# A change to a kernel

A Trainium2 kernel in raw Bass. Each change is traced through the code before it is run; then its result is given, and at the end why.

## The inputs

From the reference program:

~~~python
D_MODEL = 2048
BATCH = 1
SEQ = 256
DEPTH = 2
HEAD_DIM = 128
ROPE_THETA = 10000.0
NORM_EPS = 1e-6
A_HEADS = 8
A_WIDTH = A_HEADS * HEAD_DIM
DIL_CONFIGS = ((128, 1), (512, 4), (2048, 16))
B_HEADS = 4
B_VDIM = 2 * HEAD_DIM
B_WIDTH = B_HEADS * B_VDIM
Q_BLOCK = 128
C_HEADS = D_MODEL // HEAD_DIM
C_WIDTH = C_HEADS * HEAD_DIM
MOBA_BLOCK = 256
MOBA_TOPK = 3
MOBA_Q_CHUNK = 16
AB_IN = 3 * A_WIDTH + 3 * B_WIDTH + (A_WIDTH + B_WIDTH)
C_IN = 4 * C_WIDTH
N_AB = (DEPTH + 1) // 2
N_C = DEPTH // 2
DEPTH_2 = 1
GRID_W = 64
CTX_LEN = 256
EPS = 1e-6
D_SGU = D_MODEL // 4
SGU_HEADS = 4
SGU_HD = D_SGU // SGU_HEADS
SGU_CHUNK = 128
D_MLSTM = D_MODEL // 2
MLSTM_HEADS = 4
MLSTM_HD = D_MLSTM // MLSTM_HEADS
MLSTM_CHUNK = 128
QK_CONV = 3
D_POOL = D_MODEL // 4
POOL_WINDOWS = (2, 4, 8, 16)
POOL_GC = D_POOL // len(POOL_WINDOWS)
N_GATES = 2 * 2 * MLSTM_HEADS
OFF_U = 0
OFF_V = OFF_U + D_SGU
OFF_P = OFF_V + D_SGU
OFF_Q = OFF_P + D_POOL
OFF_O = OFF_Q + D_MLSTM
def setup_inputs(seed=0):
    out = dict(first_inputs(seed))
    for name, value in second_inputs(seed + 1).items():
        if name != "x":
            out[name + "_2"] = value
    return out
def setup_inputs(seed=0):
    import zlib
    import numpy as np
    out = dict(_drawn_inputs(seed))
    spreads = {}
    factors = {'norm_ab': 3.896,
     'subln_ab': 7.206,
     'norm_c': 8.0,
     'final_norm': 2.671,
     'ctx_2': 4.337,
     'c_ctx_2': 4.682,
     'ada_b_2': 2.958,
     'norm_mix_2': 4.111,
     'norm_ffn_2': 19.4,
     'sgu_norm_2': 8.0,
     'sgu_b_2': 4.645,
     'mlstm_norm_2': 41.325,
     'pool_scale_2': 3.379,
     'qk_conv_2': 3.021}
    for name, (base, spread) in spreads.items():
        noise = np.random.default_rng([zlib.crc32(name.encode()), seed]).standard_normal(out[name].shape)
        drawn = base * np.exp(spread * noise) if base else spread * noise
        out[name] = __import__('jax').numpy.asarray(drawn.astype(out[name].dtype))
    for name, factor in factors.items():
        out[name] = (out[name] * factor).astype(out[name].dtype)
    return out
~~~

## The kernel

This version passes the check below. Parts that the changes do not touch are left out, as marked.

~~~python
import math
from contextlib import ExitStack
import numpy as np
import concourse.bass as bass
from concourse import mybir
F32, F32R, BF16 = mybir.dt.float32, mybir.dt.float32r, mybir.dt.bfloat16
I32, U32 = mybir.dt.int32, mybir.dt.uint32
ALU, ACT, AX = mybir.AluOpType, mybir.ActivationFunctionType, mybir.AxisListType
P = 128
S = 256
T = S // P
D = 2048
K = D // P
HD = 128
EPS = 1e-6
NEG = -1e30
N = 512
# ... lines 18 to 21 left out
PRE = 4
GRID_W, WINDOWS = 64, (2, 4, 8, 16)
MH, MD = 4, 256
U_AT, V_AT, PL_AT, Q_AT, O_AT, K_AT, VM_AT, G_AT = 0, 512, 1024, 1536, 2560, 3584, 4608, 5632
PH, PK, NK = 8, 16, 128
# ... lines 27 to 49 left out
def window_tables():
    rows, cols = S // GRID_W, GRID_W
    both = []
    for w in WINDOWS:
        bound = lambda n: (np.clip(np.arange(n) - w // 2, 0, n), np.clip(np.arange(n) - w // 2 + w, 0, n))
        (rlo, rhi), (clo, chi) = bound(rows), bound(cols)
        r, c = np.arange(S) // cols, np.arange(S) % cols
# ... lines 57 to 61 left out
def kernel_body(nc, A, out):
    ctx = ExitStack()
    with ctx:
# ... lines 65 to 67 left out
        XT_AT = X_AT + 16384
        RAW_AT = XT_AT + 32768
        WS_AT = RAW_AT + 32768
# ... lines 71 to 80 left out
        def sem(name):
            return ctx.enter_context(nc.semaphore(name))
        h = at("h", [P, T, 4 * D], H_AT)
        h_r = at("h_r", [P, T, 4 * D], H_AT, F32R)
        x = at("x", [P, T, D], X_AT)
        xt_hi = at("xt_hi", [P, K, S], XT_AT, F32R)
        xt_lo = at("xt_lo", [P, K, S], XT_AT + 16384, F32R)
        raw = at("raw", [P, RAW, KC, N], RAW_AT)
        w_hi = at("w_hi", [P, WS, N], WS_AT, F32R)
        w_lo = at("w_lo", [P, WS, N], WS_AT + 8192, F32R)
        ada_ring = at("ada_ring", [P, 2, D], RAW_AT + 16384)
        xn = at("xn", [P, T, D], WS_AT)
        eye = const("eye_sb", [P, P])
        ones = const("ones", [P, P])
        small = const("small", [P, 64])
# ... lines 96 to 106 left out
        m_row = [const(f"m_row{i}", [P, D]) for i in range(2)]
# ... lines 108 to 123 left out
        row_w = at("row_w", [P, D], m_row1_at)
        ctx_raw = at("ctx_raw", [P, T, D], XT_AT)
        ctx_xn = at("ctx_xn", [P, T, D], XT_AT + 16384)
        xc_hi, xc_lo = (at(n, [P, K, S], H_AT + 16384 + i * 32768, F32R) for i, n in enumerate(("xc_hi", "xc_lo")))
        xn2 = at("xn2", [P, T, D], RAW_AT + 16384)
# ... lines 129 to 146 left out
        acc = [at(f"acc{i}", [P, D], WS_AT + 16384 + i * 8192) for i in range(2)] + [at(f"acc{i + 2}", [P, D], m_row1_at - 8192 + i * 8192) for i in range(2)]
# ... lines 148 to 175 left out
        junk = at("junk", [P, T, N], WS_AT + 28672)
        parts = at("parts", [P, T, 3, D], H_AT + 40960, BF16)
        rest = at("rest", [P, 2, 512], RAW_AT + 24576)
        hf_rows = nc.dram_tensor("hf_rows", (3, S, D), BF16, kind="Internal").ap()
        key_s = [at(f"key_s{t}", [P, 16, NK], H_AT + 8192 + t * 8192) for t in range(T)]
        key_tail = at("key_tail", [P, 4, NK], XT_AT)
        pq_t = [at(f"pq_t{i}", [P, T, 4, P], H_AT + 24576 + i * 4096) for i in range(2)]
        less = [at(f"less{t}", [P, 4, NK], o) for t, o in ((0, WS_AT + 16384), (1, XT_AT + 26624))]
# ... lines 184 to 198 left out
        keys = at("keys", [P, 2, NK], RAW_AT + 31744)
# ... lines 200 to 211 left out
        row_ring = const("row_ring", [P, 2, D], BF16)
# ... lines 213 to 215 left out
        u_ring = at("u_ring", [P, 4, D], WS_AT)
        placed_w = [at(f"placed_w{t}", [P, NK, P], o) for t, o in ((0, H_AT), (1, XT_AT))]
        v_raw = [at(f"v_raw{i}", [P, D], o) for i, o in enumerate((WS_AT + 16384, WS_AT + 24576, first_const, first_const + 8192))]
# ... lines 219 to 222 left out
        xe = [at(f"xe{t}", [P, D], XT_AT + t * 8192) for t in range(T)]
        last_w = at("last_w", [P, D], XT_AT + 16384)
        gated = at("gated", [P, T, N], H_AT)
        bank = ctx.enter_context(nc.psum_tensor("bank", [P, 8, 512], F32))
        x_landed = [sem(f"x_landed{i}") for i in range(4)]
# ... lines 228 to 234 stand in the diff
        chunk_multiplied = sem("chunk_multiplied")
        ada_landed = [sem(f"ada_landed{i}") for i in range(2)]
        ada_used = sem("ada_used")
        evacuated = sem("evacuated")
        norm_step, act_step = sem("norm_step"), sem("act_step")
        blocks_turned, hi_written, lo_written = sem("blocks_turned"), sem("hi_written"), sem("lo_written")
        second_ready = sem("second_ready")
        roped, qk_turned, qk_copied, scored, shifted = sem("roped"), sem("qk_turned"), sem("qk_copied"), sem("scored"), sem("shifted")
        exped, weighed, p_turned, p_copied, mixed, mix_taken = (sem(n) for n in ("exped", "weighed", "p_turned", "p_copied", "mixed", "mix_taken"))
        names = """silu_done acc_summed row_taken gates_multiplied ml_a ml_row ml_exp conv_turned convolved conv_silu conv_scaled
# ... lines 245 to 256 stand in the diff
        block = ctx.enter_context(nc.Block())
        plan = {}
        chunks = tiles = 0
        for name, n in (("ab_in", 16), ("ab_out", 4), ("c_in", 16), ("c_out", 4)):
            plan[name] = dict(n=n, c0=chunks, t0=tiles)
            chunks += n * Q
            tiles += n
        weights = {"ab_in": A["w_in_ab"][0], "ab_out": A["w_out_ab"][0], "c_in": A["w_in_c"][0], "c_out": A["w_out_c"][0]}
        for name, n, first in (("ctx", 4, K_AT), ("lat", 11, 0), ("mix_out", 4, 0), ("wq", 4, 0)):
            plan[name] = dict(n=n, c0=chunks, t0=tiles, **{"from": first})
            chunks += n * Q
            tiles += n + n % 2
        weights.update(ctx=A["w_in_2"][0], lat=A["w_in_2"][0], mix_out=A["w_out_2"][0], wq=A["peer_wq_2"][0])
# ... lines 270 to 280 stand in the diff
            w = weights[g["name"]].rearrange("(q k p) n -> q p k n", k=KC, p=P)
            def tile(n, dt):
                for q in range(Q):
                    c = g["c0"] + Q * n + q
                    sp.wait_ge(raw_used, KC * (c + 1))
                    sp.dma_start(raw[:, q % RAW, :, :], w[order[q]][:, :, dt(n)]).then_inc(w_landed[q % RAW], 16)
            with sp.Fori(0, g["n"]) as n:
                tile(n, lambda n: bass.ds(n * N + g.get("from", 0), N))
        def pairs_then_rest(eng, n, body, start=0):
            m = (n - start) // 2
            if m:
                with eng.Fori(0, m) as i:
# ... lines 293 to 296 left out
        def take_h(act, g, n, s):
            act.wait_ge(chunk_multiplied, PRE + g["c0"] * KC + K * (n + 1))
            act.sem_inc(passed, 1)
            for t in range(T):
                last = act.activation(h[:, t, bass.ds(n * N + g.get("to", 0), N)], bank[:, 2 * s + t, :], ACT.Copy)
            last.then_inc(evacuated, 1)
        def gemm_act(act, g, take=False):
# ... lines 304 to 314 left out
            if take:
                take_h(act, g, g["n"] - 1, (g["n"] - 1) % 2)
                if g["n"] % 2:
                    act.sem_inc(evacuated, 1)
# ... lines 319 to 349 left out
        def newton(dve, r, root, v, tmp):
            dve.reciprocal(r, root)
            dve.drain()
            dve.tensor_tensor(tmp, r, r, ALU.mult)
            dve.drain()
            dve.tensor_tensor(tmp, tmp, v, ALU.mult)
            dve.drain()
# ... lines 357 to 374 stand in the diff
        def x_turn_pe(pe, v, i):
            if v:
                pe.wait_ge(evacuated, PRE + plan["ab_out"]["t0"] + i // 2 + 1)
            else:
                pe.wait_ge(x_landed[i // 2], 16)
            if i >= 2:
# ... lines 381 to 410 left out
        def layer_norm_act(act, v, s):
# ... lines 412 to 418 left out
            if s == 6:
                if v:
                    act.wait_ge(evacuated, PRE + plan["ab_out"]["t0"] + 4)
                    act.activation(h[:, 1, 6144:6144 + D], x[:, 1, :], ACT.Square, accum_out=small[:, 1:2])
# ... lines 423 to 425 left out
                act.activation(h[:, 0, 6144:6144 + D], x[:, 0, :], ACT.Square, accum_out=small[:, 0:1]).then_inc(act_step, 1)
            if s == 13:
                act.wait_ge(norm_step, PRE + 3 * v + 1)
                act.activation(small[:, 4:4 + T], small[:, 2:2 + T], ACT.Sqrt).then_inc(act_step, 1)
            if s == K + WS:
                act.wait_ge(norm_step, PRE + 3 * v + 3)
        def layer_norm_dve(dve, v, s):
# ... lines 433 to 439 left out
            if v == 0 and s == 7:
                for i in range(4):
                    dve.wait_ge(x_landed[i], 16)
                dve.tensor_tensor_reduce(h[:, 1, 6144:6144 + D], x[:, 1, :], x[:, 1, :], 1.0, 0.0, ALU.mult, ALU.add, small[:, 1:2])
                dve.drain()
            if s == 10:
                dve.wait_ge(act_step, PRE + 2 * v + 1)
                dve.tensor_scalar(small[:, 2:2 + T], small[:, 0:T], 1.0 / D, EPS, ALU.mult, ALU.add).then_inc(norm_step, 1)
            if s == 15:
                dve.wait_ge(act_step, PRE + 2 * v + 2)
                newton(dve, small[:, 6:6 + T], small[:, 4:4 + T], small[:, 2:2 + T], small[:, 62:62 + T])
                dve.drain().then_inc(norm_step, 2)
# ... lines 452 to 473 left out
        def ada_pool(pool):
            w = A["ada_w_2"][0].rearrange("(k p) n -> k p n", p=P)
            def load(i, g, k):
                pool.wait_ge(ada_used, PRE + i - 1)
                pool.dma_start(ada_ring[:, i % 2, :], w[k, :, g * D:(g + 1) * D]).then_inc(ada_landed[i % 2], 16)
            pool.wait_ge(x_landed[3], 16)
            pool.dma_start(c_col[:, :, :], A["c_cols"]).then_inc(c_landed, 16)
            load(0, 0, 0)
            load(1, 0, 1)
            for dst, src in ((lam_in, "lam_ab"), (rope_cos, "rope_cos"), (rope_sin, "rope_sin"), (dil_neg, "dilated_neg"),
                             (dil_count, "dilated_count"), (cau_neg, "causal_neg"), (g_c, "norm_c"), (ada_bias, "ada_b_cols"),
                             (g_mix, "norm_mix_2"), (g_ffn, "norm_ffn_2"), (wg, "w_gates")):
                pool.dma_start(dst[:, :, :] if len(dst.shape) == 3 else dst[:, :], A[src]).then_inc(const_landed, 16)
            pool.dma_start(gate_b[:, :], A["b_gate_2"].partition_broadcast(P)).then_inc(const_landed, 16)
            pool.dma_start(subln[:, :], A["subln_ab"].rearrange("a n -> (a n)").partition_broadcast(P)).then_inc(const_landed, 16)
# ... lines 489 to 508 left out
        def modulate(dve, i, v, k, to, last=True):
# ... lines 510 to 547 left out
        def layer_sp(sp, L):
            g = L["into"]
            w = weights[g["name"]].rearrange("(q k p) n -> q p k n", k=KC, p=P)
            for n in range(16):
                at_ = L["groups"][n // 4][COLUMNS[n % 4]]
                for q in range(Q):
                    c = g["c0"] + Q * n + q
                    if L["name"] == "ab" and n == 0 and q < 4:
                        sp.dma_start(x[:, :, q * N:(q + 1) * N], A["x"][0].rearrange("(t p) d -> p t d", p=P)[:, :, q * N:(q + 1) * N]).then_inc(x_landed[q], 16)
                    sp.wait_ge(raw_used, KC * (c + 1))
                    sp.dma_start(raw[:, q % RAW, :, :], w[q][:, :, at_:at_ + N]).then_inc(w_landed[q % RAW], 16)
# ... lines 559 to 561 left out
            for i in range(4 * Q):
                n, kk = out_slot(KC * i)
                sp.wait_ge(raw_used, KC * (g["c0"] + i + 1))
                sp.dma_start(raw[:, i % RAW, :, :], w[(kk // KC + first) % Q][:, :, n * N:(n + 1) * N]).then_inc(w_landed[i % RAW], 16)
        def layer_act(act, L):
            g = L["into"]
            for s in range(256):
# ... lines 569 to 573 left out
                if L["name"] == "ab" and s == 2:
                    act.wait_ge(rows_cleared, 1)
                    act.dma_start(acc[2][0:1, :], A["ada_b_rows"][:, 0, :]).then_inc(bias_row_landed, 16)
# ... lines 577 to 600 left out
        def layer_pe(pe, L):
# ... lines 602 to 616 left out
            for s in range(64):
# ... lines 618 to 630 left out
                if n == 0 and kk % 2 == 0:
                    pe.wait_ge(y_low, L["p0"] + kk // 2 + 1)
                multiply_pe(pe, g, s, n, kk, y_block)
        def layer_dve(dve, L):
# ... lines 635 to 664 left out
            if not ab:
                dve.drain().then_inc(row_summed, 1)
            g = L["out"]
            for s in range(64):
# ... lines 669 to 676 left out
                if not ab:
                    if s in (16, 28):
                        sum_cols_dve(dve, (s - 16) // 12, 1)
                    if s == 28:
# ... lines 681 to 683 left out
                        last.then_inc(mod_ready, 1)
                    ctx_norm_dve(dve, s)
                split_lo_dve(dve, g, s)
                if ab and s == 6:
                    dve.wait_ge(bias_row_landed, 16)
# ... lines 689 to 752 left out
        def rope_dve(dve, L, p, c):
            pr = pair(L, p)
            src = h[:, :, pr[c]:pr[c] + 256].rearrange("p t (h d) -> p t h d", h=2)
# ... lines 756 to 765 left out
            dve.tensor_tensor(src, src, r, ALU.add).then_inc(roped, 1)
        def turn_qk_pe(pe, L, p):
# ... lines 768 to 770 left out
            if p % 2 == 0 and pr["n"]:
                pe.wait_ge(y_low, pr["n"])
# ... lines 773 to 837 left out
        def turn_p_pe(pe, L, p):
            pr = pair(L, p)
            pe.wait_ge(weighed, PRE + pr["n"] + 1)
            if p % 2:
                pe.wait_ge(y_low, pr["n"])
# ... lines 843 to 864 left out
        def square_act(act, L, p):
# ... lines 866 to 869 left out
            last.then_inc(mix_squared, 1)
        def vary_dve(dve, p):
            dve.wait_ge(mix_squared, p + 1)
            dve.tensor_scalar(stat[:, 22:24], stat[:, 20:22], 1.0 / 256, EPS, ALU.mult, ALU.add).then_inc(mix_varied, 1)
        def root_act(act, p):
            act.wait_ge(mix_varied, p + 1)
            act.activation(stat[:, 24:26], stat[:, 22:24], ACT.Sqrt).then_inc(mix_rooted, 1)
        def weigh_z_pool(pool, i):
            if LAYER["ab"]["groups"][i]["kind"] == "difference":
# ... lines 879 to 881 left out
                pool.tensor_tensor(z, z, wide(subln[:, :].unsqueeze(1).unsqueeze(1), [P, T, 2, 256]), ALU.mult).then_inc(z_weighed, 1)
        def out_dve(dve, L, p):
            pr = pair(L, p)
            if pr["kind"] == "difference":
                dve.wait_ge(mix_rooted, p + 1)
# ... lines 887 to 890 left out
                dve.wait_ge(z_weighed, p // 2 + 1)
# ... lines 892 to 902 left out
        def turn_y_pe(pe, L, p):
# ... lines 904 to 910 left out
            last.then_inc(y_turned, 1)
        def y_high_act(act, L, p):
            pr = pair(L, p)
            act.wait_ge(y_turned, pr["n"] + 1)
            act.activation(h_r[:, :, pr["q"]:pr["q"] + 256], bank[:, 4, :].rearrange("p (t n) -> p t n", t=T), ACT.Copy).then_inc(y_high, 1)
        def y_low_dve(dve, L, p):
            pr = pair(L, p)
            dve.wait_ge(y_high, pr["n"] + 1)
            dve.tensor_tensor(h_r[:, :, pr["k"]:pr["k"] + 256], bank[:, 4, :].rearrange("p (t n) -> p t n", t=T),
                              h_r[:, :, pr["q"]:pr["q"] + 256].bitcast(F32), ALU.subtract).then_inc(y_low, 1)
# ... lines 921 to 941 left out
        def sum_row_pe(pe, i):
            pe.wait_ge(bias_row_landed, 16 * (i - 1))
            pe.wait_ge(row_summed, i - 1)
            for c in range(4):
                last = pe.matmul(bank[:, 4 + c, :], ones[:, :], acc[i][:, c * 512:(c + 1) * 512], start=True, stop=True)
            last.then_inc(row_multiplied, 1)
        def take_row_act(act, i):
            act.wait_ge(row_multiplied, i + 1)
            act.activation(m_row[i][:, :].rearrange("p (c n) -> p c n", c=4), bank[:, 4:8, :], ACT.Copy).then_inc(row_taken, 1)
# ... lines 951 to 973 left out
        def square_first_act(act, src, spare):
            act.activation(spare[:, 0, :], src[:, 0, :], ACT.Square, accum_out=small[:, 0:1]).then_inc(act_step, 1)
        def square_second_dve(dve, u, src, spare):
            dve.tensor_tensor_reduce(spare[:, 1, :], src[:, 1, :], src[:, 1, :], 1.0, 0.0, ALU.mult, ALU.add, small[:, 1:2])
            dve.drain()
            dve.wait_ge(act_step, PRE + 2 * u + 1)
            dve.tensor_scalar(small[:, 2:2 + T], small[:, 0:T], 1.0 / D, EPS, ALU.mult, ALU.add).then_inc(norm_step, 1)
        def root_both_act(act, u):
            act.wait_ge(norm_step, PRE + 3 * u + 1)
            act.activation(small[:, 4:4 + T], small[:, 2:2 + T], ACT.Sqrt).then_inc(act_step, 1)
        def root_both_dve(dve, u):
            dve.wait_ge(act_step, PRE + 2 * u + 2)
            newton(dve, small[:, 6:6 + T], small[:, 4:4 + T], small[:, 2:2 + T], small[:, 62:62 + T])
            dve.drain().then_inc(norm_step, 2)
        def normalise_one_act(act, u, t, src, to):
            act.wait_ge(norm_step, PRE + 3 * u + 3)
            act.activation(to[:, t, :], src[:, t, :], ACT.Copy, scale=small[:, 6 + t:7 + t]).then_inc(second_ready, 1)
        def ctx_norm_act(act, s):
            if s == 5:
                act.dma_start(ctx_raw[:, :, :], A["ctx_2"][0].rearrange("(t p) d -> p t d", p=P)).then_inc(ctx_landed, 16)
# ... lines 994 to 998 left out
            if s == 28:
                act.dma_start(row_w[:, :], A["final_norm"].partition_broadcast(P)).then_inc(aux_landed, 16)
                for dst, src in ((flip, "flip"), (order_neg, "order_neg"), (conv_w, "qk_conv_2"), (sgu_b, "sgu_b_2")):
                    act.dma_start(dst[:, :] if len(dst.shape) == 2 else dst[:, :, :], A[src]).then_inc(ctx_landed, 16)
            if s in (29, 31):
                normalise_one_act(act, 2, (s - 29) // 2, ctx_raw, ctx_xn)
            if s == 34:
                act.wait_ge(mod_ready, 1)
# ... lines 1007 to 1243 left out
        def ctx_conv_dve(dve, i):
            src, dst = bank[:, 4 + i % 4, 0:S], conv_c[i % 2]
# ... lines 1246 to 1412 left out
        def conv_dve(dve, i):
            b = conv_blocks()[i][3]
            src, dst = bank[:, 4 + i % 4, 0:S], conv[i % 2]
# ... lines 1416 to 1494 left out
        def ml_start_pe(pe):
# ... lines 1496 to 1504 left out
            pe.wait_ge(cols_taken, 8)
            pe.wait_ge(coefs_taken, 2)
# ... lines 1507 to 1562 left out
        def unit_act(act, ci):
            us = units(ci)
            u0 = 8 * ci
            for j in range(10):
# ... lines 1567 to 1573 left out
                if ci and j >= 2:
# ... lines 1575 to 1578 left out
                    last = act.activation(square_y[j % 2][:, :], h[:, t, Q_AT + hh * MD:Q_AT + (hh + 1) * MD], ACT.Square,
                                          accum_out=small[:, 40 + 4 * t + hh:41 + 4 * t + hh])
# ... lines 1581 to 1617 left out
        def mixers_pe(pe):
            pe.wait_ge(evacuated, PRE + plan["lat"]["t0"] + 12)
            pe.wait_ge(aux_landed, 16 * 6)
# ... lines 1621 to 1652 left out
        def mix_turn_pe(pe, p):
# ... lines 1654 to 1656 left out
            if p >= 4:
                pe.wait_ge(lo_written, PRE + NG * 4 + p - 3)
                pe.wait_ge(y_ready, 2 * (p - 3))
# ... lines 1660 to 1683 left out
        def mix_gemm_dve(dve):
            g = plan["mix_out"]
            dve.wait_ge(out_square, 1)
            dve.tensor_scalar(small[:, 16:24], small[:, 40:48], 1.0 / MD, EPS, ALU.mult, ALU.add).then_inc(out_root, 1)
# ... lines 1688 to 1701 left out
            dve.drain().then_inc(row_summed, 1)
            dve.wait_ge(chunk_multiplied, PRE + g["c0"] * KC + K * 4)
            take_gated(dve, 3, 1)
        def norm_y_dve(dve):
# ... lines 1706 to 1708 left out
            for half in range(2):
                for t in range(T):
                    for hh in (2 * half, 2 * half + 1):
                        y, o = (h[:, t, a + hh * MD:a + (hh + 1) * MD] for a in (Q_AT, O_AT))
                        dve.scalar_tensor_tensor(y, y, small[:, 32 + 4 * t + hh:33 + 4 * t + hh], o, ALU.mult, ALU.mult).then_inc(y_ready, 1)
# ... lines 1714 to 1724 left out
        def mix_gemm_act(act):
            g = plan["mix_out"]
            act.wait_ge(out_root, 1)
            act.activation(small[:, 24:32], small[:, 16:24], ACT.Sqrt).then_inc(out_root, 1)
# ... lines 1729 to 1740 left out
            for dst, src in ((keys, "peer_keys_2"), (count16, "count16")):
                act.dma_start(dst[:, :] if len(dst.shape) == 2 else dst[:, :, :], A[src]).then_inc(keys_landed, 16)
            square_tile_act(act, 3)
        def square_tile_act(act, n):
# ... lines 1745 to 1748 left out
            if n == 3:
                last.then_inc(act_step, 1)
                act.wait_ge(norm_step, PRE + 16)
                act.activation(small[:, 4:4 + T], small[:, 2:2 + T], ACT.Sqrt).then_inc(act_step, 1)
        def ffn_rms_dve(dve):
            dve.wait_ge(act_step, PRE + 11)
            dve.tensor_reduce(small[:, 0:T], small[:, 16:24].rearrange("p (t n) -> p t n", t=T), AX.X, ALU.add)
            dve.drain()
            dve.tensor_scalar(small[:, 2:2 + T], small[:, 0:T], 1.0 / D, EPS, ALU.mult, ALU.add).then_inc(norm_step, 1)
            dve.wait_ge(act_step, PRE + 12)
# ... lines 1759 to 1762 left out
            last.then_inc(norm_step, 2)
        def ffn_turn_pe(pe, i):
            if i == 0:
                pe.wait_ge(norm_step, PRE + 18)
# ... lines 1767 to 1809 left out
        def store_parts_act(act):
# ... lines 1811 to 1813 left out
            act.dma_start(count128[:, :], A["count128"]).then_inc(keys_landed, 16)
# ... lines 1815 to 1941 left out
        def name_experts(dve, t):
# ... lines 1943 to 1967 left out
            dve.scalar_tensor_tensor(expert_f[:, t, :], side[:, t, 0, :], float(NK), side[:, t, 1, :], ALU.mult, ALU.add)
# ... lines 1969 to 1973 left out
        def gate_dve(dve, t):
            g3 = gate_f[:, t, :].rearrange("p (h k) -> p h k", h=PH)
            dve.wait_ge(gate_exped, t + 1)
            dve.tensor_reduce(gate_s[:, 8 * t:8 * t + 8], g3, AX.X, ALU.add)
# ... lines 1978 to 1982 left out
        def take_choice_dve(dve, t):
            o = slice(t * P, (t + 1) * P)
# ... lines 1985 to 1990 left out
            dve.drain().then_inc(idx_ready, 1)
# ... lines 1992 to 2024 left out
        TOK = 8
        PASSES = S // TOK
        def rows_slot(j):
            return row_ring[64 * (j % 2):64 * (j % 2) + 3, j // 2 % 2, :]
        def experts_pool(pool):
            half = PASSES // T
            def passes(i0):
                with pool.Fori(0, half) as i:
                    for b in range(2):
                        n0 = TOK * (i + i0) + 4 * b
                        pool.tensor_copy(idx4[b][:, :], idx[:, bass.ds(n0, 4)]).then_inc(indices_copied, 1)
                        pool.wait_ge(indices_copied, 2 * (i + i0) + b + 1)
                        pool.sem_inc(passed_pool, 1)
                        for j in range(4):
                            pool.wait_ge(halves_read, 2 * PRE + 2 * (n0 + j) - 6)
                            pool.sem_inc(passed_pool, 1)
                            pool.indirect_dma_start(u_ring[:, j, :], None, A["peer_u_2"][0],
                                                    bass.IndirectOffsetOnAxis(ap=idx4[b][:, j:j + 1], axis=0)).then_inc(u_landed[j], 16)
            pool.wait_ge(rings_free, 1)
            for t in range(T):
                pool.wait_ge(idx_ready, t + 1)
                passes(t * half)
        def experts_sp(sp):
            sp.wait_ge(hf_stored, 48)
            sp.wait_ge(rings_free, 1)
            with sp.Fori(0, PASSES) as i:
                for j in range(TOK):
                    sp.wait_ge(half_spread, 2 * PRE + 2 * (TOK * i + j) - 6)
                    sp.dma_start(rows_slot(j), hf_rows[:, bass.ds(TOK * i + j, 1), :].rearrange("a o d -> (a o) d")).then_inc(rows_landed[j % 4], 16)
        GATE_PASS, TURN_PASS = 13, 14
        def experts_pe(pe):
            def row(m, j):
                n = TOK * m + j
                pe.wait_ge(rows_landed[j % 4], 16 * (2 * m + j // 4 + 1))
                for hf in range(2):
                    pe.wait_ge(halves_read, 2 * PRE + 2 * n + hf - 1)
# ... lines 2061 to 2064 left out
                    last.then_inc(half_spread, 1)
            def place(m, j):
                n = TOK * m + j
                if j % 4 == 0:
                    pe.wait_ge(weights_taken, PRE + 2 * m + j // 4 - 1)
                pe.wait_ge(one_hot, PRE + n + 1)
                pe.matmul(bank[:, 4 + j // 4, (j % 4) * P:(j % 4 + 1) * P], hot_side1[:, j % 4, :], hot_side0[:, j % 4, :],
                          start=True, stop=True).then_inc(placed, 1)
# ... lines 2073 to 2082 left out
            with pe.Fori(0, PASSES - 1 - TURN_PASS) as i:
                tokens(i + TURN_PASS, TOK + 2)
            tokens(PASSES - 1, TOK)
        def experts_act(act):
            def take(g, t, b):
                act.wait_ge(placed, PRE + 4 * g + 4)
                act.sem_inc(passed, 1)
                act.activation(placed_w[t][:, :, bass.ds(4 * g - t * P, 4)], bank[:, 4 + b, :].rearrange("p (j c) -> p c j", j=4),
                               ACT.Copy).then_inc(weights_taken, 1)
            def mark(m, j):
                n = TOK * m + j
                at_ = bass.ds(n, 1)
                act.wait_ge(placed, PRE + n - 3)
                act.sem_inc(passed, 1)
# ... lines 2097 to 2101 left out
            def weigh(m, j):
                n = TOK * m + j
                act.wait_ge(halves_read, 2 * PRE + 2 * n + 2)
                act.activation(act_out[:, j:j + 1], act_in[:, j:j + 1], ACT.Gelu_apprx_tanh, bias=act_half[:, j:j + 1])
                act.drain()
                act.activation(hot_side0[:, j % 4, :], hot_side0[:, j % 4, :], ACT.Copy, scale=act_out[:, j:j + 1]).then_inc(one_hot, 1)
# ... lines 2108 to 2116 left out
            half = PASSES // T
            act.wait_ge(idx_ready, 1)
# ... lines 2119 to 2125 left out
            act.wait_ge(idx_ready, 2)
# ... lines 2127 to 2130 left out
            tokens(PASSES - 1, 1, 1, TOK)
            take(2 * PASSES - 1, T - 1, 1)
        def experts_dve(dve):
            def dot(m, j):
                n = TOK * m + j
                dve.wait_ge(u_landed[j % 4], 16 * (2 * m + j // 4 + 1))
                for hf in range(2):
                    u = u_ring[:, j % 4, hf * 1024:(hf + 1) * 1024]
                    dve.wait_ge(half_spread, 2 * PRE + 2 * n + hf + 1)
                    dve.tensor_tensor_reduce(u, u, bank[:, 2 * hf:2 * hf + 2, :].rearrange("p b n -> p (b n)"), 1.0, 0.0,
                                             ALU.mult, ALU.add, (act_in, act_half)[hf][:, j:j + 1]).then_inc(halves_read, 1)
            later = choose_later_dve(dve)
            half = PASSES // T
# ... lines 2144 to 2154 left out
            with dve.Fori(0, PASSES - half) as i:
                for j in range(TOK):
                    dot(i + half, j)
        def passes_of_blocks(eng, body):
            body(0, True)
            with eng.Fori(0, NK // 4 - 1) as i:
# ... lines 2161 to 2172 stand in the diff
            def four(m, first):
                for j in range(4):
                    b = 4 * m + j
                    act.wait_ge(values_multiplied, 2 * PRE + 4 * b - 4)
                    act.sem_inc(passed, 1)
                    for t in range(T):
                        last = act.activation(vw_hi[:, j % 2, t * P:(t + 1) * P], placed_w[t][:, bass.ds(b, 1), :].rearrange("p o n -> p (o n)"), ACT.Copy)
                    last.then_inc(vw_high, 1)
                    act.wait_ge(v_landed[j], 16 * (m + 1))
                    for c in range(4):
                        act.wait_ge(values_multiplied, 2 * PRE + 4 * b + c - 3)
                        act.activation(w_hi[:, c, :], v_raw[j][:, c * N:(c + 1) * N], ACT.Copy).then_inc(values_high, 1)
            passes_of_blocks(act, four)
        def values_dve(dve):
            def four(m, first):
                for j in range(4):
                    b = 4 * m + j
                    dve.wait_ge(vw_high, PRE + b + 1)
                    dve.sem_inc(passed, 1)
                    for t in range(T):
                        o = slice(t * P, (t + 1) * P)
                        last = dve.tensor_tensor(vw_lo[:, j % 2, o], placed_w[t][:, bass.ds(b, 1), :].rearrange("p o n -> p (o n)"),
                                                 vw_hi[:, j % 2, o].bitcast(F32), ALU.subtract)
                    last.then_inc(vw_low, 1)
                    for c in range(4):
# ... lines 2198 to 2210 stand in the diff
                    b = 4 * m + j
                    pe.wait_ge(vw_low, PRE + b + 1)
                    for c in range(4):
                        pe.wait_ge(values_split, PRE + 4 * b + c + 1)
                        for t in range(T):
                            o = bank[:, 4 * t + c, :]
# ... lines 2217 to 2220 left out
                        last.then_inc(values_multiplied, 1)
            passes_of_blocks(pe, four)
        def pe_program(pe):
            pe.sem_inc(chunk_multiplied, PRE)
            for s_ in (blocks_turned, qk_turned, scored, p_turned, mixed, placed):
                pe.sem_inc(s_, PRE)
            for s_ in (half_spread, values_multiplied):
                pe.sem_inc(s_, 2 * PRE)
# ... lines 2229 to 2234 left out
            pe.wait_ge(ml_taken, 8)
            update_pe(pe, 16, 0)
            pe.wait_ge(upd_taken, 24)
            unit_pe(pe, 1)
            mix_gemm_pe(pe)
# ... lines 2240 to 2249 stand in the diff
            act.dma_start(eye[:, :], A["eye"]).then_inc(eye_landed, 16)
            act.dma_start(g_ab[:, :], A["norm_ab"]).then_inc(eye_landed, 16)
            layer_act(act, LAYER["ab"])
            layer_act(act, LAYER["c"])
            ctx_gemm_act(act)
            lat_gemm_act(act)
            ml_start_act(act)
            unit_act(act, 0)
            update_act(act, 16, 0)
            unit_act(act, 1)
            mix_gemm_act(act)
            wq_act(act)
# ... lines 2262 to 2273 stand in the diff
            for s_ in (evacuated, norm_step, lo_written, roped, shifted, weighed, mix_taken, one_hot, values_split, vw_low, ada_used):
                dve.sem_inc(s_, PRE)
            dve.memset(ones[:, :], 1.0)
            dve.memset(acc[2][:, :], 0.0).then_inc(rows_cleared, 1)
            layer_dve(dve, LAYER["ab"])
# ... lines 2279 to 2283 left out
            update_dve(dve, 16, 0)
            unit_dve(dve, 1)
            mix_gemm_dve(dve)
            ffn_rms_dve(dve)
            wq_dve(dve)
# ... lines 2289 to 2309 stand in the diff
        @block.scalar
        def _(act):
            act_program(act)
        @block.gpsimd
        def _(pool):
            ada_pool(pool)
            experts_pool(pool)
        @block.sync
        def _(sp):
            for name in ("ab", "c"):
                layer_sp(sp, LAYER[name])
            stream_sp(sp, plan["ctx"])
            lat_gemm_sp(sp)
            stream_sp(sp, plan["mix_out"], [MIX_ORDER[KC * q] // KC for q in range(Q)])
# ... lines 2324 to 2332 stand in the diff
    keep = ("x", "w_in_ab", "w_out_ab", "w_in_c", "w_out_c", "subln_ab", "final_norm", "ctx_2", "ada_w_2", "w_in_2", "w_out_2",
            "peer_wq_2", "peer_u_2", "peer_v_2", "norm_final_2")
    a = {k: i[k] for k in keep}
    a.update({k: _columns(i[k]) for k in ("norm_ab", "norm_c", "norm_mix_2", "norm_ffn_2")})
    a["lam_ab"] = i["lam_ab"][0].T
    a["c_cols"] = np.stack([_columns(i["c_2"]), _columns(i["c_ctx_2"])], 1)
    a["ada_b_cols"] = _columns(i["ada_b_2"]).reshape(P, 6, K)
    a["ada_b_rows"] = i["ada_b_2"].reshape(1, 6, D)[:, 2::3, :]
# ... lines 2341 to 2350 left out
def kernel(**inputs):
# ... lines 2352 to 2355 left out
    A = {k: nc.dram_tensor(f"in_{k}", v.shape, mybir.dt.from_np(v.dtype), kind="ExternalInput").ap() for k, v in arrays.items()}
    out = nc.dram_tensor("out", (1, S, D), F32, kind="ExternalOutput").ap()
    kernel_body(nc, A, out)
    result = run_bass_kernel_spmd(nc, [{f"in_{k}": v for k, v in arrays.items()}], core_ids=[0])
    return result.results[0]["out"]
~~~

## The check

Each version is built for the chip and then run in the instruction-level simulator with its race detector on. The run must end, and the outputs must be finite and agree with the reference within bounds. A version can fail by a data race, a semaphore race, a deadlock, NaN or inf, wrong values, a read of memory that it has not written, or a refusal by the build. The simulator fills memory that was never written with NaN and refuses most reads of bytes that still belong to an earlier tile.

## Change 1, to the kernel above

~~~diff
--- before.py
+++ after.py
@@ -228,7 +228,6 @@
         eye_landed, c_landed, const_landed, aux_landed = (sem(n) for n in ("eye_landed", "c_landed", "const_landed", "aux_landed"))
         w_landed = [sem(f"w_landed{i}") for i in range(RAW)]
         out_stored = sem("out_stored")
-        stage_done = sem("stage_done")
         passed, passed_pool = sem("passed"), sem("passed_pool")
         raw_used = sem("raw_used")
         hi_ready = sem("hi_ready")
@@ -245,12 +244,12 @@
             upd_weighed upd_multiplied upd_taken ml_weighted ml_scored ml_taken ml_mixed ml_exponent ml_exped ml_scaled
             mix_ready mix_multiplied mix_scaled mix_gelu mix_square out_root out_square full_ready part_copied part_rest part_low
             back_turned hf_stored pq_copied pq_turned keys_copied keys_scored gate_shifted gate_exped chosen chosen_turned
-            rings_free half_spread halves_read placed one_hot weights_taken values_free indices_copied values_high values_split values_multiplied vw_high vw_low gelued wg_ready idx_ready mix_squared mix_varied mix_rooted z_weighed y_turned y_high y_low row_summed rows_cleared bias_row_landed row_multiplied x_scaled mod_ready gates_added decays_spread coefs_taken k_turned cols_taken y_ready sgu_landed"""
+            rings_free half_spread halves_read placed one_hot weights_taken indices_copied values_high values_split values_multiplied vw_high vw_low gelued wg_ready idx_ready mix_squared mix_varied mix_rooted z_weighed y_turned y_high y_low row_summed rows_cleared bias_row_landed row_multiplied x_scaled mod_ready gates_added decays_spread coefs_taken k_turned cols_taken y_ready last_added last_squared last_root last_rooted out_scaled sgu_landed"""
         (silu_done, acc_summed, row_taken, gates_multiplied, ml_a, ml_row, ml_exp, conv_turned, convolved, conv_silu, conv_scaled,
          upd_weighed, upd_multiplied, upd_taken, ml_weighted, ml_scored, ml_taken, ml_mixed, ml_exponent, ml_exped, ml_scaled,
          mix_ready, mix_multiplied, mix_scaled, mix_gelu, mix_square, out_root, out_square, full_ready, part_copied, part_rest, part_low,
          back_turned, hf_stored, pq_copied, pq_turned, keys_copied, keys_scored, gate_shifted, gate_exped, chosen, chosen_turned,
-         rings_free, half_spread, halves_read, placed, one_hot, weights_taken, values_free, indices_copied, values_high, values_split, values_multiplied, vw_high, vw_low, gelued, wg_ready, idx_ready, mix_squared, mix_varied, mix_rooted, z_weighed, y_turned, y_high, y_low, row_summed, rows_cleared, bias_row_landed, row_multiplied, x_scaled, mod_ready, gates_added, decays_spread, coefs_taken, k_turned, cols_taken, y_ready, sgu_landed) = (sem(n) for n in names.split())
+         rings_free, half_spread, halves_read, placed, one_hot, weights_taken, indices_copied, values_high, values_split, values_multiplied, vw_high, vw_low, gelued, wg_ready, idx_ready, mix_squared, mix_varied, mix_rooted, z_weighed, y_turned, y_high, y_low, row_summed, rows_cleared, bias_row_landed, row_multiplied, x_scaled, mod_ready, gates_added, decays_spread, coefs_taken, k_turned, cols_taken, y_ready, last_added, last_squared, last_root, last_rooted, out_scaled, sgu_landed) = (sem(n) for n in names.split())
         rows_landed = [sem(f"rows_landed{i}") for i in range(4)]
         u_landed = [sem(f"u_landed{i}") for i in range(4)]
         v_landed = [sem(f"v_landed{i}") for i in range(4)]
@@ -270,11 +269,6 @@
         plan["ctx"]["to"] = K_AT
         for name in plan:
             plan[name]["name"] = name
-        stages = {"pe": 0, "act": 0, "dve": 0}
-        def end_of_stage(eng, who):
-            stages[who] += 1
-            eng.drain().then_inc(stage_done, 1)
-            eng.wait_ge(stage_done, 3 * stages[who])
         def wide(ap, shape):
             return ap.broadcast_to(shape)
         def stream_sp(sp, g, order=range(Q)):
@@ -357,18 +351,6 @@
             dve.tensor_scalar(tmp, tmp, -0.5, 1.5, ALU.mult, ALU.add)
             dve.drain()
             dve.tensor_tensor(r, r, tmp, ALU.mult)
-        def rstd_act(act, src, u):
-            act.activation(xn[:, 0, :], src[:, 0, :], ACT.Square, accum_out=small[:, 0:1]).then_inc(act_step, 1)
-            act.wait_ge(norm_step, PRE + 3 * u + 1)
-            act.activation(small[:, 4:4 + T], small[:, 2:2 + T], ACT.Sqrt).then_inc(act_step, 1)
-        def rstd_dve(dve, u, src):
-            dve.tensor_tensor_reduce(xn[:, 1, :], src[:, 1, :], src[:, 1, :], 1.0, 0.0, ALU.mult, ALU.add, small[:, 1:2])
-            dve.drain()
-            dve.wait_ge(act_step, PRE + 2 * u + 1)
-            dve.tensor_scalar(small[:, 2:2 + T], small[:, 0:T], 1.0 / D, EPS, ALU.mult, ALU.add).then_inc(norm_step, 1)
-            dve.wait_ge(act_step, PRE + 2 * u + 2)
-            newton(dve, small[:, 6:6 + T], small[:, 4:4 + T], small[:, 2:2 + T], small[:, 62:62 + T])
-            dve.drain().then_inc(norm_step, 1)
         def group(xt, g):
             return xt[:, (g % GQ) * 4:(g % GQ) * 4 + 4, (g // GQ) * P:(g // GQ + 1) * P]
         LATE = (38, 42, 46, 50, 55, 59)
@@ -2161,12 +2143,15 @@
                 body(i + 1, False)
         def values_sp(sp):
             table = A["peer_v_2"][0].rearrange("(b p) d -> b p d", p=P)
-            sp.wait_ge(values_free, 1)
             def four(m, first):
                 for j in range(4):
                     b = 4 * m + j
                     if not first:
                         sp.wait_ge(values_split, PRE + 4 * b - 12)
+                    elif j < 2:
+                        sp.wait_ge(halves_read, 2 * PRE + 2 * (S - 1 + j))
+                    elif j == 2:
+                        sp.wait_ge(weights_taken, PRE + 2 * PASSES)
                     sp.dma_start(v_raw[j][:, :], table[bass.ds(b, 1)].rearrange("o p d -> p (o d)")).then_inc(v_landed[j], 16)
             passes_of_blocks(sp, four)
         def values_act(act):
@@ -2198,13 +2183,35 @@
                         dve.wait_ge(values_high, PRE + 4 * b + c + 1)
                         dve.tensor_tensor(w_lo[:, c, :], v_raw[j][:, c * N:(c + 1) * N], w_hi[:, c, :].bitcast(F32), ALU.subtract).then_inc(values_split, 1)
             passes_of_blocks(dve, four)
-            dve.wait_ge(values_multiplied, 2 * PRE + 4 * NK)
-            for t in range(T):
-                sums = bank[:, 4 * t:4 * t + 4, :].rearrange("p b n -> p (b n)")
-                dve.tensor_tensor(xe[t][:, :], sums, m_row[1][:, :], ALU.mult)
-            dve.drain()
-            for t in range(T):
-                dve.tensor_tensor(x[:, t, :], x[:, t, :], xe[t][:, :], ALU.add)
+            for c in range(4):
+                dve.wait_ge(values_multiplied, 2 * PRE + 4 * (NK - 1) + c + 1)
+                cols = slice(c * N, (c + 1) * N)
+                for t in range(T):
+                    dve.tensor_tensor(xe[t][:, cols], bank[:, 4 * t + c, :], m_row[1][:, cols], ALU.mult)
+                dve.drain()
+                for t in range(T):
+                    dve.tensor_tensor(x[:, t, cols], x[:, t, cols], xe[t][:, cols], ALU.add).then_inc(last_added, 1)
+        def last_norm_act(act):
+            act.dma_start(last_w[:, :], A["norm_final_2"].partition_broadcast(P)).then_inc(aux_landed, 16)
+            for c in range(4):
+                cols = slice(c * N, (c + 1) * N)
+                for t in range(T):
+                    act.wait_ge(last_added, T * c + t + 1)
+                    last = act.activation(xe[t][:, cols], x[:, t, cols], ACT.Square, accum_out=small[:, 16 + 4 * t + c:17 + 4 * t + c])
+            act.drain().then_inc(last_squared, 1)
+            act.wait_ge(last_root, 1)
+            act.activation(small[:, 4:4 + T], small[:, 2:2 + T], ACT.Sqrt).then_inc(last_rooted, 1)
+        def last_norm_dve(dve):
+            dve.wait_ge(last_squared, 1)
+            dve.tensor_reduce(small[:, 0:T], small[:, 16:24].rearrange("p (t n) -> p t n", t=T), AX.X, ALU.add)
+            dve.drain()
+            dve.tensor_scalar(small[:, 2:2 + T], small[:, 0:T], 1.0 / D, EPS, ALU.mult, ALU.add).then_inc(last_root, 1)
+            dve.wait_ge(last_rooted, 1)
+            newton(dve, small[:, 6:6 + T], small[:, 4:4 + T], small[:, 2:2 + T], small[:, 62:62 + T])
+            dve.wait_ge(aux_landed, 16 * 7)
+            dve.drain()
+            for t in range(T):
+                dve.scalar_tensor_tensor(x[:, t, :], x[:, t, :], small[:, 6 + t:7 + t], last_w[:, :], ALU.mult, ALU.mult).then_inc(out_scaled, 1)
         def values_pe(pe):
             def four(m, first):
                 for j in range(4):
@@ -2240,10 +2247,7 @@
             wq_pe(pe)
             choose_turn_pe(pe, 0)
             experts_pe(pe)
-            end_of_stage(pe, "pe")
             values_pe(pe)
-            end_of_stage(pe, "pe")
-            end_of_stage(pe, "pe")
         def act_program(act):
             for s_ in (hi_ready, act_step, hi_written, qk_copied, exped, p_copied, gelued, weights_taken, values_high, vw_high):
                 act.sem_inc(s_, PRE)
@@ -2262,12 +2266,9 @@
             gate_exp_act(act, 0)
             act.wait_ge(keys_landed, 48)
             experts_act(act)
-            end_of_stage(act, "act")
+            act.drain()
             values_act(act)
-            end_of_stage(act, "act")
-            act.dma_start(last_w[:, :], A["norm_final_2"].partition_broadcast(P)).then_inc(aux_landed, 16)
-            rstd_act(act, x, 6)
-            end_of_stage(act, "act")
+            last_norm_act(act)
         def dve_program(dve):
             dve.sem_inc(raw_used, RAW * KC)
             dve.sem_inc(halves_read, 2 * PRE)
@@ -2289,21 +2290,12 @@
             choose_dve(dve)
             dve.sem_inc(rings_free, 1)
             experts_dve(dve)
-            end_of_stage(dve, "dve")
-            dve.sem_inc(values_free, 1)
             values_dve(dve)
-            end_of_stage(dve, "dve")
-            rstd_dve(dve, 6, x)
-            dve.wait_ge(aux_landed, 16 * 7)
-            for t in range(T):
-                dve.scalar_tensor_tensor(x[:, t, :], x[:, t, :], small[:, 6 + t:7 + t], last_w[:, :], ALU.mult, ALU.mult)
-            end_of_stage(dve, "dve")
+            last_norm_dve(dve)
         aux_ready, aux_summed, ctx_landed, keys_landed = (sem(n) for n in ("aux_ready", "aux_summed", "ctx_landed", "keys_landed"))
-        TOTAL = [0]
         @block.vector
         def _(dve):
             dve_program(dve)
-            TOTAL[0] = stages["dve"]
         @block.tensor
         def _(pe):
             pe_program(pe)
@@ -2324,9 +2316,10 @@
             stream_sp(sp, plan["wq"])
             experts_sp(sp)
             values_sp(sp)
-            sp.wait_ge(stage_done, 3 * TOTAL[0])
-            sp.dma_start(out[0].rearrange("(t p) d -> p t d", p=P), x[:, :, :]).then_inc(out_stored, 16)
-            sp.wait_ge(out_stored, 16)
+            for t in range(T):
+                sp.wait_ge(out_scaled, t + 1)
+                sp.dma_start(out[0, t * P:(t + 1) * P, :], x[:, t, :]).then_inc(out_stored, 16)
+            sp.wait_ge(out_stored, 16 * T)
 def _columns(a):
     return np.ascontiguousarray(np.reshape(a, (-1, P)).T)
 def host_layout(i):
~~~

### Trace

1. The diff in order.
   - `stage_done` goes.
   - `values_free` leaves both name lists. `last_added`, `last_squared`, `last_root`, `last_rooted` and `out_scaled` enter both.
   - `end_of_stage` and `stages` go.
   - `rstd_act` and `rstd_dve` go.
   - `values_sp`: `values_free` is replaced by waits on `halves_read` and `weights_taken` before `v_raw`.
   - `values_dve`: the tail works column by column on banks c and 4+c, `xe` and `x`.
   - New `last_norm_act` and `last_norm_dve` use `last_w`, `xe` and `small` 0:8 and 16:24.
   - `pe_program`, `act_program` and `dve_program` lose their barriers. ACT keeps a bare drain.
   - SP stores `out` in two halves.

2. Names. The string and the tuple lose and gain the same names in the same positions. Two semaphores go and five come, net +3. The visible names come to well under 200, and the Trainium skill's overview gives 256 per core. The printed users of `end_of_stage`, `values_free`, `TOTAL` and `rstd_*` are all removed.

3. Waits that went with the barriers.
   - First barrier: PE, ACT and DVE finish experts before any values work, and SP starts loading after it.
   - Second: all values work ends before the final norm.
   - Third: the scaled `x` is complete before the store.

   Each needs a replacement.

4. `v_raw[0]` and `v_raw[1]`. They start at WS_AT+16384 and WS_AT+24576. `u_ring[:, j]` is at WS_AT+8192j, so these are slots 2 and 3. Could SP overwrite a row still being multiplied? DVE increments `halves_read` twice per token from a preset of 2*PRE=8. The last user of slot 2 is token 254, whose second increment brings 8+510=518. The j=0 wait is 8+2*255=518. Slot 3 ends at token 255 with 520, and the j=1 wait is 8+2*256=520. Both are exact. The gathers into those slots were already waited for by `dot` through `u_landed`.

5. `v_raw[2]` and `v_raw[3]` lie over `first_const`; which constants are there is left out. Could an expert reader still be live? SP has passed `halves_read` 520, so every dot is complete. It then waits `weights_taken` >= PRE+64=68. ACT presets 4 and adds one per `take`, g=0..63, so 68 is the last take, `take(2 * PASSES - 1, T - 1, 1)`, the last printed line of `experts_act`. That take waited `placed` >= 4+252+4=260, the final placement, so PE is finished too. Pool's index reads ended before `u_landed`, which the dots waited for. The j=3 load follows the same waits on SP. Closed for any constant in that region.

6. `w_hi` is at WS_AT (slot 0) and `w_lo` at WS_AT+8192 (slot 1). ACT's first `w_hi` write has a `values_multiplied` wait of 8-3=5, already met by the preset 8. The line before it is `act.wait_ge(v_landed[j], 16 * (m + 1))`; that load started only at `halves_read` 518, after token 252. ACT's last `weigh` also waited for 8+510+2=520. `w_lo` is written by DVE after `values_high`, and token 253 finished under that same count.

7. `vw_hi` and `vw_lo` have their addresses left out. ACT's first write has only the satisfied wait `2 * PRE + 4 * b - 4`=4. Which expert work can be alive then? ACT's final take needed `placed` 260, which needed `one_hot` for token 255, which needed `halves_read` 520, which needed all of `half_spread`. PE, DVE dots, SP rows and Pool gathers are all behind it, so an overlap with any expert buffer is ordered.

8. ACT reading its own `placed_w`. The skill's VectorE page warns that a same-engine read after a write is unsafe unaided, and mentions ScalarE too. Here `act.drain()` stands between the last take and `values_act`. DVE reads `placed_w` only after `vw_high` >= PRE+b+1, incremented by ACT work past that drain.

9. PSUM at the start of values. PE will write banks 0 to 7. Banks 0..3 were read by dots, and banks 4 and 5 by takes. PE's first matmul waits `vw_low` >= 5, which follows DVE's `vw_high` wait and so the last take. DVE issued that subtract after its dots. No unfinished reader shares a bank with the new writes.

10. Loads in the loop: for b=4, `values_split` >= 4+16-12=8, the four pieces of block 0. For b=127 the value is 500, which is block 123 complete. Unchanged and exact.

11. Tail of `values_dve`. `values_multiplied` rises once per c, after both t, from 8. Block 127 gives 8+508+1=517 at c=0 and 520 at c=3, and the waits are 517, 518, 519, 520. While DVE reads banks 0 and 4, PE writes 1 and 5: different banks, which the skill's PSUM page allows. Each multiply has one PSUM input. The contents of the matmul flags are left out, but block 127 is the last for each bank.

12. `xe` over `placed_w[1]`. That tile starts at XT_AT with 512 bytes per block, so `xe[0]` and `xe[1]` cover blocks 0..31. By 517 those blocks' ACT and DVE reads are long complete. `xe` is drained before the add reads it. The next c touches other columns.

13. `last_w` at XT_AT+16384 covers blocks 32..47. ACT issues the DMA after `values_act`, having waited 8+508+3-3=516, so PE has finished block 126, which needed `vw_low` for it. Readers of blocks 32..47 are done. Could it hit `vw_hi` or `vw_lo`? Those live alongside the whole of `placed_w[1]`, so they cannot share those bytes in a passing kernel. `aux_landed` reaches 16*7, the total the old tail waited for.

14. `last_norm_act`. `last_added` takes 1..8 in order (c,t), and the waits are 2c+t+1: first 1, middle (c=2,t=0) 5, last 8. ACT reads the finished slice of `x` and overwrites the `xe` slice that the incrementing add had read. The sums go to 16..19 for t=0 and 20..23 for t=1, matching the reduce over `small[:, 16:24]` with `"p (t n)"`. ACT drains before `last_squared`.

15. `last_norm_dve`. The reduce is drained before the scale. `last_root` 1 releases Sqrt and `last_rooted` 1 releases `newton`, which drains inside. After its last multiply a drain precedes the use of `small[:, 6 + t:7 + t]`. `x` is overwritten after `last_squared`, so the squares have finished reading. The mean still divides by D=2048.

16. Store. `out_scaled` 1 and 2 release rows 0..127 and 128..255. Both sides are [128, 2048]. `out_stored` totals 32, the final wait. No wait points backward: PE needs ACT and DVE, the tail needs PE, and SP needs the tail.

17. Nothing found fails. The riskiest new access is the load into `v_raw[2]` over unseen constants. It closes with `sp.wait_ge(weights_taken, PRE + 2 * PASSES)` behind the `halves_read` 520 wait. The forecast is a pass, with the remaining doubt in omitted addresses and lines.

Verdict before the run: it passes the check (chance of passing: 90 in 100).

### Result

The version passed the check. It also gave the right result on a Trainium2 chip.

## Why change 1 passed

A near version failed with a data race:

~~~text
RaceCondition: Single-core race (core 0)
READ(placed_w1_211) without proper synchronization with prior op WRITE(placed_w1_211) which is Activation instruction #3254, but this READ is only synchronized with Activation instructions through #3253.
Prior Instruction I-19969 : ACT Activation out=[dt.float32@placed_w1_211_set+124:[[16384, 128], [128, 128], [1, 4]]] in=[dt.float32@bank_set+2560:[[4096, 128], [1, 128], [128, 4]], 0, 1, 0] func=ActivationFunctionType.Copy  update:S[weights_taken]++1
[cut]
~~~

From that version to this one:

~~~diff
--- before.py
+++ after.py
@@ -2267,4 +2267,5 @@
             act.wait_ge(keys_landed, 48)
             experts_act(act)
+            act.drain()
             values_act(act)
             last_norm_act(act)
~~~

The place most easily broken is the hand-over inside ACT. The last `take` writes `placed_w[1]`, and `values_act` then copies `placed_w[t][:, bass.ds(b, 1), :]` into `vw_hi` behind only `act.wait_ge(values_multiplied, 2 * PRE + 4 * b - 4)`. At b=0 that is 4, already met by the preset 8. The first `v_landed` wait comes after this copy, so it cannot help. `act.drain()` after `experts_act(act)` keeps the order.

The near version differs only by lacking that line. Its message names I-19969, ACT's Copy into `placed_w1` at offset 124 from `bank` offset 2560, incrementing `weights_taken`. Offset 124 is 4*63-128 and 2560 is bank 5, so this is `take(2 * PASSES - 1, T - 1, 1)`. The READ is ordered only through Activation instruction #3253, one short of #3254. The message does not name the reader; it is likely the t=1 copy into `vw_hi` at b=0. If the reader is that ACT copy, the detector does not count program order on ACT as synchronisation; that one `act.drain()` on ACT removes the report agrees with this. The Trainium skill's VectorE page also measures a stale same-engine read on ScalarE, for an accumulator output used as the next `scale`; this copy pair on a chip was not run.

The trace in hindsight. The forecast was right. Step 8 decided it: it set `act.drain()` between the last take and `values_act`, which is the near version's only difference. Recounting steps 4 to 6 gives 518, 520, 68 and 260; steps 10 to 13 give 8, 500, 517 to 520 and 516; step 14 ends at 8 and step 16 at 32. Step 5 rested on the omitted layout at `first_const`, step 7 on the omitted addresses of `vw_hi` and `vw_lo`, step 11 on omitted matmul flags, and step 13 inferred its non-overlap from the passing kernel. The pass settles these for the simulator, and the chip run gave the right result.

To carry over. When a stage barrier that contained a drain is removed, check each engine's first reads after it against that same engine's last writes before it. A wait already met by a preset, or one placed after the read, does not order them; here a drain did.
